# A change to a kernel

A Trainium2 kernel in raw Bass. Each change is traced through the code before it is run; then its result is given, and at the end why.

## The inputs

From the reference program:

~~~python
D_MODEL = 2048
BATCH = 1
SEQ = 256
DEPTH = 1
DEC_BATCH = 1
DEC_SEQ = 64
PAST_LEN = 128
CHUNK = 64
N_PAST_CHUNKS = 8
A_REACH = N_PAST_CHUNKS * CHUNK
HEAD_DIM = 128
H_A = 8
H_B = 8
W_A = H_A * HEAD_DIM
W_B = H_B * HEAD_DIM
REL_CLIP = 128
N_REL = 2 * REL_CLIP + 1
D_FF = 4 * D_MODEL
D_PLE = 256
Q_BLOCK = 128
RMS_EPS = 1e-6
D_IN = 3 * W_A + 3 * W_B + H_B + 2 * D_MODEL
SPLITS = [int(s) for s in np.cumsum([W_A, W_A, W_A, W_B, W_B, W_B, H_B, D_MODEL])]
SCALE = HEAD_DIM ** -0.5
NEG = -1e30
kernel_name = 'hybrid_chunkband_fox_stream_step'
_drawn_inputs = setup_inputs
def setup_inputs(seed: int = 0) -> dict:
    key = jax.random.key(seed)
    ks = jax.random.split(key, 32)
    f32 = jnp.float32
    la = min(A_REACH, PAST_LEN)
    def nrm(k, shape, scale=1.0):
        return jax.random.normal(k, shape, f32) * scale
    def gain(k, shape):
        return 1.0 + 0.05 * jax.random.normal(k, shape, f32)
    return {
        'x_prompt': nrm(ks[0], (BATCH, SEQ, D_MODEL)),
        'x_sample': nrm(ks[1], (DEC_BATCH, DEC_SEQ, D_MODEL)),
        'p_prompt': nrm(ks[2], (DEPTH, BATCH, SEQ, D_PLE)),
        'p_sample': nrm(ks[3], (DEPTH, DEC_BATCH, DEC_SEQ, D_PLE)),
        'cache_a_k': nrm(ks[4], (DEPTH, DEC_BATCH, la, H_A, HEAD_DIM)),
        'cache_a_v': nrm(ks[5], (DEPTH, DEC_BATCH, la, H_A, HEAD_DIM)),
        'cache_b_k': nrm(ks[6], (DEPTH, DEC_BATCH, PAST_LEN, H_B, HEAD_DIM)),
        'cache_b_v': nrm(ks[7], (DEPTH, DEC_BATCH, PAST_LEN, H_B, HEAD_DIM)),
        'cache_b_logf': jax.nn.log_sigmoid(3.0 + nrm(ks[8], (DEPTH, DEC_BATCH, PAST_LEN, H_B))),
        'g_mix': gain(ks[9], (DEPTH, D_MODEL)),
        'w_in': nrm(ks[10], (DEPTH, D_MODEL, D_IN), D_MODEL ** -0.5),
        'b_f': 3.0 + 0.5 * jax.random.normal(ks[11], (DEPTH, H_B), f32),
        'rel_bias': nrm(ks[12], (DEPTH, H_A, N_REL), 0.1),
        'w_a_proj': nrm(ks[13], (DEPTH, W_A, D_MODEL), W_A ** -0.5),
        'w_b_proj': nrm(ks[14], (DEPTH, W_B, D_MODEL), W_B ** -0.5),
        'w_o': nrm(ks[15], (DEPTH, D_MODEL, D_MODEL), D_MODEL ** -0.5),
        'g_mlp': gain(ks[16], (DEPTH, D_MODEL)),
        'w_up': nrm(ks[17], (DEPTH, D_MODEL, D_FF), D_MODEL ** -0.5),
        'w_down': nrm(ks[18], (DEPTH, D_FF, D_MODEL), D_FF ** -0.5),
        'g_ple': gain(ks[19], (DEPTH, D_MODEL)),
        'w_ple_gate': nrm(ks[20], (DEPTH, D_MODEL, D_MODEL), D_MODEL ** -0.5),
        'w_ple_proj': nrm(ks[21], (DEPTH, D_PLE, D_MODEL), D_PLE ** -0.5),
        'g_final': gain(ks[22], (D_MODEL,)),
    }
def setup_inputs(seed=0):
    import zlib
    import numpy as np
    out = dict(_drawn_inputs(seed))
    spreads = {}
    factors = {'cache_b_logf': 20.643, 'rel_bias': 7.67, 'g_ple': 22.38}
    for name, (base, spread) in spreads.items():
        noise = np.random.default_rng([zlib.crc32(name.encode()), seed]).standard_normal(out[name].shape)
        drawn = base * np.exp(spread * noise) if base else spread * noise
        out[name] = __import__('jax').numpy.asarray(drawn.astype(out[name].dtype))
    for name, factor in factors.items():
        out[name] = (out[name] * factor).astype(out[name].dtype)
    return out
~~~

## The kernel

This version passes the check below. Parts that the changes do not touch are left out, as marked.

~~~python
import numpy as np
import concourse.bass as bass
from concourse import mybir
F32 = mybir.dt.float32
F32R = mybir.dt.float32r
ALU = mybir.AluOpType
ACT = mybir.ActivationFunctionType
AX_X = mybir.AxisListType.X
P = 128
D_MODEL = 2048
HEADS = 8
HD = 128
PAST = 128
NEW = 64
SEQ = 256
TOK = NEW + SEQ
KEYS = PAST + TOK
KB = D_MODEL // P
D_FF = 4 * D_MODEL
QUARTERS = D_FF // D_MODEL
D_PLE = 256
CHUNK = 64
SLAB_KB = 8
SLAB = SLAB_KB * P
SLOTS = 4
EPS = 1e-6
SCALE = HD ** -0.5
NEG = -1e30
REL_CLIP = 128
BIAS_ROW = 384
S0, S1 = 0, PAST + NEW
P0, P1, P2 = S1, S1 + P, S1 + P + SEQ
UNITS = 2 * HEADS
T_UNIT = 0
T_MERGE = T_UNIT + 3 * UNITS
T_OUT = T_MERGE + 3 * KB
T_FF = T_OUT + KB
T_PLE = T_FF + QUARTERS * 2 * KB
T_GATE = T_PLE + 2
T_END = T_GATE + KB
MIX, MLP, PLE, FINAL = range(4)
HEAD = 3
HEAD_SLABS = [2 * t for t in range(HEAD)] + [2 * t + 1 for t in range(HEAD)]
HEAD_BANKS = (2, 3, 0)
X_CHUNKS = ((0, 2), (2, 2), (4, 4), (8, 4), (12, 4))
WF_STEP = 24
WF_LOW = 32
WF_COLS = WF_STEP * (KB - 1) + P
Y_ROWS = ((0, 0, P), (P, 0, P), (TOK - P, P - (TOK - 2 * P), TOK - 2 * P))
Y_BLOCKS = 4
Y_PIECES = tuple((rows, group) for group in range(KB // Y_BLOCKS) for rows in range(len(Y_ROWS)))
Y_BANKS = (0, 1, 2, 3, 7, 4 + T_GATE % 2, 4 + (T_GATE + KB - 1) % 2)
class Panel:
    def __init__(self, first, stride=0, turn=0):
        self.first, self.stride, self.turn = first, stride, turn
        self.half = first % 2
    def plus(self, n):
        return Panel(self.first + n, self.stride, self.turn)
    def count(self, per=1, add=0):
        fixed = per * self.first + add
        return fixed + self.turn * (per * self.stride) if self.stride else fixed
    def loads(self):
        fixed = 16 * (self.first // 2 + 1)
        return fixed + self.turn * (8 * self.stride) if self.stride else fixed
class Unit:
    def __init__(self, head, mixer):
        self.head, self.mixer = head, mixer
    def count(self, per=1, add=0):
        return self.head * (2 * per) + (per * self.mixer + add)
def hybrid_layer(nc, io):
    from contextlib import ExitStack
    with ExitStack() as ctx:
        def sb(name, shape, dt=F32):
            return ctx.enter_context(nc.sbuf_tensor(name, shape, dt))
        def sem(name):
            return ctx.enter_context(nc.semaphore(name))
        def under(name, shape, dt=F32):
            guard = nc.sbuf_tensor(name, shape, dt)
            t = guard.__enter__()
            guard.__exit__(None, None, None)
            return t
# ... lines 82 to 92 left out
        wf_raw = under("wf_raw", [P, KB * HEADS])
        m_lo = sb("m_lo", [P, KB * TOK], F32R)
        gains = sb("gains", [P, 4 * KB])
        b_f = sb("b_f", [HEADS, 1])
# ... lines 97 to 121 left out
        banks = ctx.enter_context(nc.psum_tensor("banks", [P, 8, 512], F32))
        SCORES, SAMPLE, VALUES, TURNED = 4, 5, 6, 7
        SUMS = VALUES
        GATE_BANK = 4
        FORGET = SAMPLE
        o_acc = banks[:, SAMPLE, S1:S1 + TOK]
        bias_rows = nc.dram_tensor("bias_rows", [HEADS, P, 2 * P], F32).ap()
        f_rows = nc.dram_tensor("f_rows", [HEADS, KEYS], F32).ap()
        def blk(t, n, count=1):
            return t[:, bass.ds(n * TOK, count * TOK)]
        def tm(n, count=1):
            return tmp[:, n * TOK:(n + count) * TOK]
        def squares(c):
            return ple_part[:, c * 4 * TOK:(c + 1) * 4 * TOK]
        def gain(which, n):
            return gains[:, bass.ds(n + which * KB, 1)]
        def f32(ap):
            return ap.bitcast(F32)
        def wf_part(low):
            first = WF_LOW * low
            pieces = wf[:, first:first + WF_STEP * (KB - 1) + HEADS]
            return bass.AP(tensor=pieces.tensor, offset=pieces.offset, ap=[pieces.ap[0], [WF_STEP, KB], [1, HEADS]])
        wf_blocks = wf_raw[:, :].rearrange("p (k c) -> p k c", c=HEADS)
        s_slab = [sem(f"slab_loaded{i}") for i in range(SLOTS)]
        s_whi = sem("slab_hi_ready")
        s_wlo = sem("slab_lo_ready")
        s_mul = sem("slab_multiplied")
        s_acc = sem("acc_read")
        s_x = [sem(f"x_chunk_loaded{i}") for i in range(len(X_CHUNKS))]
        s_first = sem("first_quarter_loaded")
        s_first_hi = sem("first_quarter_hi_ready")
        s_first_lo = sem("first_quarter_lo_ready")
        s_wf = sem("forget_weights_loaded")
        s_wf_hi = sem("forget_weights_hi_ready")
        s_wf_lo = sem("forget_weights_lo_ready")
        s_flow = sem("forget_low_rows_copied")
        s_facc = sem("forget_logits_read")
        s_small = sem("gains_loaded")
        s_forget = sem("forget_inputs_loaded")
        s_h = sem("h_loaded")
        s_const = sem("constants_ready")
        s_zero = sem("pads_zeroed")
        s_eps = sem("eps_ready")
        s_xhi = sem("x_hi_ready")
        s_xlo = sem("x_split")
        s_ohi = sem("o_hi_ready")
        s_olo = sem("o_split")
        s_mhi = sem("m_hi_ready")
        s_mlo = sem("m_split")
        s_sq = sem("square_ready")
        s_ssq = sem("square_sum_ready")
        s_sqp = sem("square_sums_cleared")
        s_sqa = sem("x_squares_scalar")
        s_sqd = sem("x_squares_added")
        s_sum = sem("token_sum_ready")
        s_row_root = sem("row_roots_ready")
        s_row_rstd = sem("row_rstd_ready")
        s_turned_y = sem("piece_turned")
        s_scaled = [sem("piece_scaled_scalar"), sem("piece_scaled_vector")]
        s_gated = [sem(f"last_block_gated{i}") for i in range(4)]
        s_root = sem("root_ready")
        s_rstd = sem("rstd_ready")
        s_fdve = sem("forget_step_vector")
        s_fact = sem("forget_step_scalar")
        s_fst = sem("forget_sums_stored")
        s_brow = sem("bias_rows_stored")
        s_ld = [sem(f"unit_inputs_loaded{m}") for m in range(2)]
        s_kv = [sem(f"kv_stored{m}") for m in range(2)]
        s_decay = sem("decay_ready")
        s_bias = [sem(f"bias_ready{m}") for m in range(2)]
        s_score = sem("scores_ready")
        s_logit = sem("logits_ready")
        s_max = sem("max_ready")
        s_exp = sem("exp_ready")
        s_inv = sem("inverse_sum_ready")
        s_prob = sem("probs_ready")
        s_vcopy = sem("value_rows_ready")
        s_turn = sem("probs_turned")
        s_tcopy = sem("turned_probs_ready")
        s_pv = sem("attended")
        s_gate = sem("gate_ready")
        s_branch = sem("branch_a_gated")
        s_merged = sem("merged_ready")
        s_p = sem("p_loaded")
        s_sqr = sem("hidden_squared")
        s_pread = sem("ple_part_read")
        s_plep = sem("ple_gated")
        s_hfin = sem("h_final_ready")
        s_hg = sem("h_gained")
        s_out = sem("outputs_stored")
        s_stored = sem("y_stored")
        s_pass = sem("wait_passed")
        def acc_count(t, add=1):
            return t.count(1, add - (2 if t.first >= T_GATE else 0))
        def token_half(t, half):
            return t[:, half * (TOK // 2):(half + 1) * (TOK // 2)]
        def y_piece(n, at_bank):
            rows, group = Y_PIECES[n]
            first, at, count = Y_ROWS[rows]
            cols = slice(group * Y_BLOCKS * P, (group + 1) * Y_BLOCKS * P)
            if at_bank:
                return banks[at:at + count, Y_BANKS[n % len(Y_BANKS)], 0:Y_BLOCKS * P]
            return y_rows[at:at + count, rows * D_MODEL + cols.start:rows * D_MODEL + cols.stop]
        def by_engine(n, e):
            return (n + 1 - e) // 2
        def after(eng, s, value):
            if not isinstance(value, int) or value > 0:
                eng.wait_ge(s, value)
        def stand(eng, s, value):
            eng.wait_ge(s, value)
            eng.sem_inc(s_pass, 1)
        block = ctx.enter_context(nc.Block())
        @block.sync
        def _(sp):
            def load_x(c):
                first, blocks = X_CHUNKS[c]
                cols = slice(first * TOK, (first + blocks) * TOK)
                sp.dma_start(h[:, cols], io["x_t"][:, cols]).then_inc(s_x[c], 16)
            def load_slab(s, slot):
                sp.dma_start(w_raw[:, slot, :], s).then_inc(s_slab[slot], 16)
            w = io["w_slabs"]
            sp.dma_start(gains[:, :], io["gains"]).then_inc(s_small, 16)
            for c in range(3):
                load_x(c)
            load_slab(w[1], 1)
            load_slab(w[2], 2)
            for c in range(3, len(X_CHUNKS)):
                load_x(c)
            load_slab(w[3], 3)
            slabs = 2 * T_END
            first = SLOTS + (slabs - SLOTS) % SLOTS
            for s in range(SLOTS, first):
                sp.wait_ge(s_wlo, s - SLOTS + 1)
                load_slab(w[s], s % SLOTS)
            with sp.Fori(0, (slabs - first) // SLOTS) as i:
                for j in range(SLOTS):
                    s = first + j
                    split = sp.snap(i * SLOTS + (s - SLOTS + 1))
                    sp.wait_ge(s_wlo, split)
                    load_slab(w[bass.ds(i * SLOTS + s, 1)].rearrange("a p n -> (a p) n"), s % SLOTS)
            for n, (rows, group) in enumerate(Y_PIECES):
                first, at, count = Y_ROWS[rows]
                cols = slice(group * Y_BLOCKS * P, (group + 1) * Y_BLOCKS * P)
                sp.wait_ge(s_scaled[n % 2], by_engine(n + 1, n % 2))
                sp.dma_start(io["y"][first + P - count if at else first:first + P, cols], y_piece(n, False)).then_inc(s_stored, 16)
            sp.wait_ge(s_stored, 16 * len(Y_PIECES))
        @block.tensor
        def _(pe):
            def multiply(t, hi, lo, ready=None, value=None, bank_read=False, second=None, between=None, base=0):
                pe_bank = base + t.half
                if bank_read:
                    pe.wait_ge(s_acc, t.first - 1)
                for half in range(2):
                    if half and between:
                        between()
                    pe.wait_ge(s_wlo, t.count(2, half + 1))
                    slot = 2 * t.half + half
                    for kk in range(SLAB_KB):
                        k = half * SLAB_KB + kk
                        if k == KB - 1 and ready:
                            pe.wait_ge(ready, value)
                        bank = pe_bank if second is None or half == 0 else second
                        out = banks[:, bank, 0:TOK]
                        ws = slice(kk * P, (kk + 1) * P)
                        xs = slice(k * TOK, (k + 1) * TOK)
                        lo_k, hi_k = (0, KB - 1) if second is None else (half * SLAB_KB, half * SLAB_KB + SLAB_KB - 1)
                        nc.tensor.matmul(out, w_hi[:, slot, ws], hi[:, xs], start=k == lo_k, stop=False)
                        nc.tensor.matmul(out, w_hi[:, slot, ws], lo[:, xs], start=False, stop=False)
                        mm = nc.tensor.matmul(out, w_lo[:, slot, ws], hi[:, xs], start=False, stop=k == hi_k)
                    mm.then_inc(s_mul, 1)
            def token_sums(n, value):
                pe.wait_ge(s_ssq, value)
                nc.tensor.matmul(banks[:, SUMS, 0:TOK], ones[:, :], ssq[:, :], start=True, stop=True).then_inc(s_sum, 1)
            def scores(u):
                m = u.mixer
                q, k, v = q_t[m], k_t[m], v_t[m]
                pe.wait_ge(s_acc, u.count(3, T_UNIT + 3))
                pe.wait_ge(s_ld[m], u.head * 80 + 80)
                after(pe, s_logit, u.count(2))
                after(pe, s_olo, u.count())
                after(pe, s_vcopy, u.count())
                nc.tensor.matmul(banks[:, SCORES, 0:P], q[:, NEW:NEW + P], k[:, S1:S1 + P], start=True, stop=True)
                nc.tensor.matmul(banks[:, SCORES, P:P + SEQ], q[:, NEW + P:TOK], k[:, S1:KEYS], start=True, stop=True)
                nc.tensor.matmul(banks[:, SAMPLE, S0:S1], q[:, 0:P], k[:, 0:S1], start=True, stop=True)
                for j in range(3):
                    tr = nc.tensor.transpose(banks[:, VALUES, j * HD:(j + 1) * HD], v[:, j * P:(j + 1) * P], ident[:, :])
                tr.then_inc(s_score, 1)
            def turn(u):
                pe.wait_ge(s_prob, u.count(3, 3))
                after(pe, s_tcopy, u.count())
                b = banks[:, TURNED, :]
                nc.tensor.transpose(b[:, 0:P], probs[:, 0:P], ident[:, :])
                nc.tensor.transpose(b[:, NEW:NEW + P], probs[:, NEW:NEW + P], ident[:, :])
                nc.tensor.transpose(b[:, P:2 * P], probs[:, P0:P1], ident[:, :])
                nc.tensor.transpose(b[:, 2 * P:3 * P], probs[:, P1:P1 + P], ident[:, :])
                nc.tensor.transpose(b[:, 3 * P:4 * P], probs[:, P1 + P:P2], ident[:, :]).then_inc(s_turn, 1)
            def attend(u):
                pe.wait_ge(s_tcopy, u.count(1, 1))
                pe.wait_ge(s_vcopy, u.count(1, 1))
                pe.wait_ge(s_logit, u.count(2, 2))
                vc = v_cache[u.mixer]
                new, first, second = (v_rows[:, j * HD:(j + 1) * HD] for j in range(3))
                nc.tensor.matmul(o_acc[:, 0:NEW], vc[:, :], probs_t[:, 0:NEW], start=True, stop=False)
                nc.tensor.matmul(o_acc[:, 0:NEW], new, probs_t[:, NEW:P], start=False, stop=True)
                nc.tensor.matmul(o_acc[:, NEW:NEW + P], first, probs_t[:, P:2 * P], start=True, stop=True)
                nc.tensor.matmul(o_acc[:, NEW + P:TOK], first, probs_t[:, 2 * P:3 * P], start=True, stop=False)
                nc.tensor.matmul(o_acc[:, NEW + P:TOK], second, probs_t[:, 3 * P:4 * P], start=False, stop=True).then_inc(s_pv, 1)
            def mix_in(t, between=None, bank_read=False):
                multiply(t, x_hi, x_lo, between=between, bank_read=bank_read)
            def unit(t, before):
                mix_in(t)
                if before:
                    scores(before)
                mix_in(t.plus(1))
                mix_in(t.plus(2), between=(lambda: turn(before)) if before else None)
                if before:
                    attend(before)
            def merge(t, first=False):
                multiply(t, o_hi, o_lo, s_olo if first else None, UNITS, second=2 + t.half)
            def head_step(t, k, slot):
                out = banks[:, HEAD_BANKS[t], 0:TOK]
                ws, xs = slice(k % SLAB_KB * P, (k % SLAB_KB + 1) * P), slice(k * TOK, (k + 1) * TOK)
                nc.tensor.matmul(out, w_hi[:, slot, ws], x_hi[:, xs], start=k == 0, stop=False)
                nc.tensor.matmul(out, w_hi[:, slot, ws], x_lo[:, xs], start=False, stop=False)
                return nc.tensor.matmul(out, w_lo[:, slot, ws], x_hi[:, xs], start=False, stop=k == KB - 1)
            def forget_step(k):
                out, ws, xs = banks[:, FORGET, 0:TOK], slice(k * WF_STEP, k * WF_STEP + P), slice(k * TOK, (k + 1) * TOK)
                nc.tensor.matmul(out, wf[:, ws], x_hi[:, xs], start=k == 0, stop=False)
                nc.tensor.matmul(out, wf[:, ws], x_lo[:, xs], start=False, stop=k == KB - 1)
            pe.wait_ge(s_wf_lo, 1)
            for half in range(2):
                for t in range(HEAD):
                    s = half * HEAD + t
                    for k in range(half * SLAB_KB, (half + 1) * SLAB_KB):
                        if t == 0:
                            pe.wait_ge(s_xlo, k + 1)
                            forget_step(k)
                        if s == 0 and k == 0:
                            pe.wait_ge(s_first_lo, 1)
                        elif k % SLAB_KB == (SLAB_KB // 2 if s == 0 else 0):
                            pe.wait_ge(s_wlo, s + 1)
                        mm = head_step(t, k, s % SLOTS)
                    mm.then_inc(s_mul, 1)
                    if s == HEAD + 1:
                        pe.wait_ge(s_const, 3)
                        token_sums(0, 1)
            unit(Panel(T_UNIT + 3), Unit(0, 0))
            with pe.Fori(1, HEADS) as i:
                t = Panel(T_UNIT, 6, i)
                unit(t, Unit(i - 1, 1))
                unit(t.plus(3), Unit(i, 0))
            last = Unit(HEADS - 1, 1)
            mix_in(Panel(T_MERGE), between=lambda: scores(last))
            mix_in(Panel(T_MERGE + 1), between=lambda: turn(last))
            attend(last)
            merge(Panel(T_MERGE + 2), first=True)
            mix_in(Panel(T_MERGE + 3))
            mix_in(Panel(T_MERGE + 4))
            merge(Panel(T_MERGE + 5))
            with pe.Fori(1, KB // 2) as i:
                t = Panel(T_MERGE, 6, i)
                for j in (0, 3):
                    mix_in(t.plus(j))
                    mix_in(t.plus(j + 1))
                    merge(t.plus(j + 2))
            with pe.Fori(0, KB // 2) as i:
                for j in range(2):
                    multiply(Panel(T_OUT + j, 2, i), m_hi, m_lo, None if j else s_mlo, KB)
            def up(t, first=False):
                multiply(t, x_hi, x_lo, s_xlo if first else None, 2 * KB)
            def down(t, quarter):
                multiply(t, o_hi, o_lo, None if t.half == (T_FF + 1) % 2 else s_olo, quarter * KB + 2 * KB)
            up(Panel(T_FF), first=True)
            token_sums(1, 1 + KB)
            up(Panel(T_FF + 1))
            with pe.Fori(1, KB // 2) as i:
                for j in range(2):
                    up(Panel(T_FF + j, 2, i))
            with pe.Fori(0, KB // 2) as i:
                for j in range(2):
                    down(Panel(T_FF + KB + j, 2, i), 0)
            with pe.Fori(1, QUARTERS) as quarter:
                with pe.Fori(0, KB // 2) as i:
                    for j in range(2):
                        up(Panel(T_FF + j, 2, quarter * KB + i))
                with pe.Fori(0, KB // 2) as i:
                    for j in range(2):
                        down(Panel(T_FF + KB + j, 2, quarter * KB + i), quarter)
            pe.wait_ge(s_mlo, KB + 2)
            for s in range(4):
                pe.wait_ge(s_wlo, 2 * T_PLE + s + 1)
                if s == 1:
                    pe.wait_ge(s_acc, T_PLE)
                after(pe, s_pread, s - 1)
                for n in range(4):
                    out = banks[:, 4 * (1 - s % 2) + n, 0:TOK]
                    for k in range(2):
                        b = 2 * n + k
                        slot = (2 * T_PLE + s) % SLOTS
                        ws, xs = slice(b * P, (b + 1) * P), slice(k * TOK, (k + 1) * TOK)
                        nc.tensor.matmul(out, w_hi[:, slot, ws], m_hi[:, xs], start=k == 0, stop=False)
                        nc.tensor.matmul(out, w_hi[:, slot, ws], m_lo[:, xs], start=False, stop=False)
                        mm = nc.tensor.matmul(out, w_lo[:, slot, ws], m_hi[:, xs], start=False, stop=k == 1)
                mm.then_inc(s_mul, 1)
            def gate(t, between=None):
                multiply(t, x_hi, x_lo, between=between, base=GATE_BANK)
# ... lines 428 to 433 left out
            def turn_piece(n):
                rows, group = Y_PIECES[n]
                first = Y_ROWS[rows][0]
                for j in range(Y_BLOCKS):
                    block = group * Y_BLOCKS + j
                    src = h[:, block * TOK + first:block * TOK + first + P]
                    tr = nc.tensor.transpose(banks[:, Y_BANKS[n % len(Y_BANKS)], j * P:(j + 1) * P], src, ident[:, :])
                tr.then_inc(s_turned_y, 1)
            ready_pieces = len(Y_BANKS) - 1
# ... lines 443 to 448 left out
            for rows, (first, at, count) in enumerate(Y_ROWS):
                out = banks[:, SUMS, rows:rows + 1]
                nc.tensor.matmul(out, ssq[:, first:first + P], ones[:, 0:1], start=True, stop=False)
                mm = nc.tensor.matmul(out, sq[:, first:first + P], ones[:, 0:1], start=False, stop=True)
            mm.then_inc(s_sum, 1)
            for n in range(ready_pieces, len(Y_PIECES)):
# ... lines 455 to 463 left out
        def _(act):
            def split_weights(t, halves=(0, 1)):
                for half in halves:
                    slot = 2 * t.half + half
                    act.wait_ge(s_slab[slot], t.loads())
                    after(act, s_mul, t.count(2, half - SLOTS + 1))
                    nc.scalar.activation(w_hi[:, slot, :], w_raw[:, slot, :], ACT.Copy).then_inc(s_whi, 1)
            def split_slab(s):
                act.wait_ge(s_slab[s % SLOTS], 16 * (s // SLOTS + 1))
                after(act, s_mul, s - SLOTS + 1)
                nc.scalar.activation(w_hi[:, s % SLOTS, :], w_raw[:, s % SLOTS, :], ACT.Copy).then_inc(s_whi, 1)
            def root(n):
                act.wait_ge(s_sum, n)
                nc.scalar.activation(mean[:, :], banks[:, SUMS, 0:TOK], ACT.Sqrt, bias=eps[:, :], scale=1.0 / D_MODEL).then_inc(s_root, 1)
            def ready_root():
                nc.scalar.activation(unused[:, :], ones[:, 0:1], ACT.Sqrt)
            def load_unit(u):
# ... lines 481 to 484 left out
                def head(t):
                    return t[bass.ds(i, 1)].rearrange("a p n -> (a p) n")
# ... lines 487 to 491 left out
                else:
                    after(act, s_bias[1], i * 3)
                    act.dma_start(f_keys[:, :], f_rows[bass.ds(i, 1), :].broadcast_to([P, KEYS])).then_inc(s_ld[1], 16)
                    act.dma_start(f_query[:, 1:3], bass.AP(tensor=f_rows.tensor, offset=i * KEYS + S1,
                                                           ap=[[1, P], [P, 2]]),
                                  allow_slow_non_contiguous=True).then_inc(s_ld[1], 16)
                    act.dma_start(f_query[0:NEW, 0:1], bass.AP(tensor=f_rows.tensor, offset=i * KEYS + PAST,
                                                               ap=[[1, NEW], [1, 1]]),
                                  allow_slow_non_contiguous=True).then_inc(s_ld[1], 16)
                act.dma_start(k_t[m][:, 0:PAST], head(io["k_cache_t"][m])).then_inc(s_ld[m], 16)
                act.dma_start(v_cache[m][:, :], head(io["v_cache"][m])).then_inc(s_ld[m], 16)
            def store_kv(u):
                m, i = u.mixer, u.head
                act.wait_ge(s_acc, u.count(3, T_UNIT + 3))
                for j, src in ((0, k_t[m][:, PAST:KEYS]), (1, v_t[m][:, NEW:NEW + TOK])):
                    out = io["kv_t"][2 * m + j][bass.ds(i, 1)].rearrange("a p n -> (a p) n")
                    act.dma_start(out, src).then_inc(s_kv[m], 16)
            def exps(u):
                act.wait_ge(s_score, u.count(1, 1))
                after(act, s_pv, u.count())
                nc.scalar.activation(v_rows[:, :], banks[:, VALUES, 0:3 * HD], ACT.Copy).then_inc(s_vcopy, 1)
                after(act, s_inv, u.count())
                for n, (rows, c, a, b) in enumerate(((P, 1, P0, P1), (P, 2, P1, P2), (NEW, 0, S0, S1))):
                    act.wait_ge(s_max, u.count(3, n + 1))
                    nc.scalar.activation(probs[0:rows, a:b], probs[0:rows, a:b], ACT.Exp, bias=neg_max[0:rows, c:c + 1],
                                         accum_out=exp_sum[0:rows, c:c + 1]).then_inc(s_exp, 1)
            def copy_turned(u):
                act.wait_ge(s_turn, u.count(1, 1))
                after(act, s_pv, u.count())
                nc.scalar.activation(probs_t[:, :], banks[:, TURNED, :], ACT.Copy).then_inc(s_tcopy, 1)
            def split_output(u):
                stand(act, s_pv, u.count(1, 1))
                nc.scalar.activation(blk(o_hi, u.head + HEADS * u.mixer), o_acc, ACT.Copy).then_inc(s_ohi, 1)
            act.dma_start(wf_raw[:, :], io["w_forget"]).then_inc(s_wf, 16)
            quarter_cols = SLAB // 2
# ... lines 527 to 536 left out
            for c, (first, blocks) in enumerate(X_CHUNKS):
                act.wait_ge(s_x[c], 16)
                for n in range(first, first + blocks):
                    nc.scalar.activation(blk(x_hi, n), blk(h, n), ACT.Copy, scale=gain(MIX, n)).then_inc(s_xhi, 1)
                if c == 0:
                    act.wait_ge(s_first, 16)
# ... lines 543 to 550 left out
            def square(c):
                nc.scalar.activation(squares(c), blk(h, 4 * c, 4), ACT.Square).then_inc(s_sqa, 1)
            square(0)
            square(1)
# ... lines 555 to 566 left out
            act.wait_ge(s_mul, HEAD + 1)
            nc.scalar.activation(tm(5)[0:HEADS], banks[WF_LOW:WF_LOW + HEADS, FORGET, 0:TOK], ACT.Copy).then_inc(s_flow, 1)
            act.wait_ge(s_brow, 16)
            load_unit(Unit(0, 0))
# ... lines 571 to 589 left out
            def unit(t, before, this):
                split_weights(t.plus(2))
                load_unit(this)
                store_kv(before)
                exps(before)
                split_weights(t.plus(3))
                split_weights(t.plus(4), (0,))
                copy_turned(before)
                split_weights(t.plus(4), (1,))
                split_output(before)
# ... lines 600 to 603 left out
            def sigmoid(t, src, dst):
                act.wait_ge(s_acc, acc_count(t))
                nc.scalar.activation(tm(dst), tm(src), ACT.Sigmoid).then_inc(s_gate, 1)
            def merged(n):
                stand(act, s_merged, n + 1)
                nc.scalar.activation(blk(m_hi, n), tm(4), ACT.Copy).then_inc(s_mhi, 1)
            def merge(t, n):
                split_weights(t.plus(2))
                sigmoid(t, 0, 1)
                split_weights(t.plus(3))
                sigmoid(t.plus(1), 2, 3)
                split_weights(t.plus(4))
                merged(n)
# ... lines 617 to 639 left out
            def residual(t, n, which):
                stand(act, s_acc, acc_count(t))
                nc.scalar.activation(blk(x_hi, n), blk(h, n), ACT.Copy, scale=gain(which, n)).then_inc(s_xhi, 1)
            with act.Fori(0, KB // 2) as i:
                for j in range(2):
# ... lines 645 to 647 left out
            def hidden(t, number, n):
                split_weights(t.plus(2))
                stand(act, s_sqr, number + 1)
                nc.scalar.activation(blk(o_hi, n), tm(1), ACT.Copy).then_inc(s_ohi, 1)
            act.wait_ge(s_mul, 2 * T_FF)
            act.wait_ge(s_xlo, 2 * KB)
# ... lines 654 to 657 left out
            act.wait_ge(s_sqr, 1)
            nc.scalar.activation(blk(o_hi, 0), tm(1), ACT.Copy).then_inc(s_ohi, 1)
            act.wait_ge(s_p, 16)
            nc.scalar.activation(m_hi[:, 0:2 * TOK], tm(4, 2), ACT.Copy).then_inc(s_mhi, 1)
# ... lines 662 to 684 left out
            for s in range(4):
                act.wait_ge(s_mul, 2 * T_PLE + s + 1)
                g = 4 * (1 - s % 2)
                nc.scalar.activation(ple_part[:, s * 4 * TOK:(s + 1) * 4 * TOK].rearrange("p (n t) -> p n t", n=4),
                                     banks[:, g:g + 4, 0:TOK], ACT.Copy).then_inc(s_pread, 1)
                split_weights(Panel(T_PLE + 2 + s // 2), (s % 2,))
            root(3)
            def gate(t, n, ahead):
                if ahead:
                    split_weights(t.plus(2))
                sigmoid(t, 0, 1)
                stand(act, s_sq, n + (2 * KB + 1))
                nc.scalar.activation(blk(h, n), blk(h, n), ACT.Copy, scale=gain(FINAL, n)).then_inc(s_hg, 1)
            with act.Fori(0, KB // 2 - 1) as i:
                for j in range(2):
                    gate(Panel(T_GATE + j, 2, i), i * 2 + j, True)
            gate(Panel(T_GATE + KB - 2), KB - 2, False)
            for part in range(2):
                act.wait_ge(s_gated[0], part + 1)
                nc.scalar.activation(token_half(tm(1), part), token_half(tm(0), part), ACT.Sigmoid).then_inc(s_gated[1], 1)
            ready_root()
            act.wait_ge(s_sum, 4)
            nc.scalar.activation(mean[:, 0:len(Y_ROWS)], banks[:, SUMS, 0:len(Y_ROWS)], ACT.Sqrt, bias=eps[:, :],
                                 scale=1.0 / D_MODEL).then_inc(s_row_root, 1)
            act.wait_ge(s_gated[3], 2)
            nc.scalar.activation(blk(h, KB - 1), blk(h, KB - 1), ACT.Copy, scale=gain(FINAL, KB - 1)).then_inc(s_hg, 1)
            act.wait_ge(s_row_rstd, 1)
            for n in range(0, len(Y_PIECES), 2):
                rows = Y_PIECES[n][0]
                first, at, count = Y_ROWS[rows]
                act.wait_ge(s_turned_y, n + 1)
                nc.scalar.activation(y_piece(n, False), y_piece(n, True), ACT.Copy, scale=rstd[at:at + count, rows:rows + 1]).then_inc(s_scaled[0], 1)
            act.wait_ge(s_out, 16 * 3)
        @block.vector
        def _(dve):
            def split_weights(t, halves=(0, 1)):
                for half in halves:
                    slot = 2 * t.half + half
                    dve.wait_ge(s_whi, t.count(2, half + 1))
                    nc.vector.tensor_tensor(w_lo[:, slot, :], w_raw[:, slot, :], f32(w_hi[:, slot, :]), ALU.subtract).then_inc(s_wlo, 1)
            def summed(t, base=0):
                dve.wait_ge(s_mul, t.count(2, 2))
                return banks[:, base + t.half, 0:TOK]
            def inverse_rms(n):
                dve.wait_ge(s_root, n)
                nc.vector.reciprocal(rstd[:, :], mean[:, :]).then_inc(s_rstd, 1)
                dve.wait_ge(s_rstd, n)
            def split_input(n, which, number):
                dve.wait_ge(s_xhi, number + 1)
                nc.vector.scalar_tensor_tensor(out=blk(x_lo, n), in0=blk(h, n), scalar=gain(which, n), in1=f32(blk(x_hi, n)),
                                               op0=ALU.mult, op1=ALU.subtract).then_inc(s_xlo, 1)
            def evacuate(t, u, what, acc=None):
                acc = summed(t) if acc is None else acc
                m = u.mixer
                after(dve, s_score, u.count(1, -1))
                if what == 0:
                    nc.vector.scalar_tensor_tensor(out=q_t[m][:, :], in0=acc, scalar=SCALE, in1=rstd[:, :],
                                                   op0=ALU.mult, op1=ALU.mult).then_inc(s_acc, 1)
                    return
                after(dve, s_kv[m], u.head * 32)
                out = k_t[m][:, PAST:KEYS] if what == 1 else v_t[m][:, NEW:NEW + TOK]
                nc.vector.tensor_tensor(out, acc, rstd[:, :], ALU.mult).then_inc(s_acc, 1)
            def logits(u):
                m = u.mixer
                dve.wait_ge(s_score, u.count(1, 1))
                dve.wait_ge(s_bias[m], u.head * (2 + m) + (2 + m))
                after(dve, s_turn, u.count())
                nc.vector.tensor_tensor(probs[:, P0:P2], banks[:, SCORES, 0:P2 - P0], bias[m][:, P0:P2], ALU.add).then_inc(s_logit, 1)
                nc.vector.tensor_tensor(probs[0:NEW, S0:S1], banks[0:NEW, SAMPLE, S0:S1], bias[m][0:NEW, S0:S1], ALU.add).then_inc(s_logit, 1)
                for n, (rows, c, a, b) in enumerate(((P, 1, P0, P1), (P, 2, P1, P2), (NEW, 0, S0, S1))):
                    if n != 1:
                        dve.wait_ge(s_logit, u.count(2, 1 + (n == 2)))
                    nc.vector.tensor_reduce(neg_max[0:rows, c:c + 1], probs[0:rows, a:b], AX_X, ALU.max, negate=True).then_inc(s_max, 1)
            def invert(u):
                dve.wait_ge(s_exp, u.count(3, 3))
                after(dve, s_prob, u.count(3))
                nc.vector.reciprocal(inv_sum[:, :], exp_sum[:, :]).then_inc(s_inv, 1)
            def split_output(u):
                dve.wait_ge(s_ohi, u.count(1, 1))
                n = u.head + HEADS * u.mixer
                nc.vector.tensor_tensor(blk(o_lo, n), o_acc, f32(blk(o_hi, n)), ALU.subtract).then_inc(s_olo, 1)
            def split_slab(s):
                dve.wait_ge(s_whi, s + 1)
                nc.vector.tensor_tensor(w_lo[:, s % SLOTS, :], w_raw[:, s % SLOTS, :], f32(w_hi[:, s % SLOTS, :]), ALU.subtract).then_inc(s_wlo, 1)
            nc.vector.memset(exp_sum[:, :], 1.0).then_inc(s_zero, 1)
            nc.vector.memset(eps[:, :], EPS).then_inc(s_eps, 1)
            nc.vector.memset(f32(wf[:, :]), 0.0).then_inc(s_zero, 1)
            dve.wait_ge(s_small, 16)
            dve.wait_ge(s_wf_hi, 1)
            nc.vector.tensor_tensor(wf_part(1), wf_blocks, f32(wf_part(0)), ALU.subtract).then_inc(s_wf_lo, 1)
            quarter_cols = SLAB // 2
            for c, (first, blocks) in enumerate(X_CHUNKS):
                for n in range(first, first + blocks):
                    split_input(n, MIX, n)
                if c == 0:
                    dve.wait_ge(s_first_hi, 1)
                    nc.vector.tensor_tensor(w_lo[:, 0, 0:quarter_cols], w_raw[:, 0, 0:quarter_cols], f32(w_hi[:, 0, 0:quarter_cols]),
                                            ALU.subtract).then_inc(s_first_lo, 1)
                elif c == 1:
                    dve.wait_ge(s_whi, 1)
                    nc.vector.tensor_tensor(w_lo[:, 0, quarter_cols:SLAB], w_raw[:, 0, quarter_cols:SLAB], f32(w_hi[:, 0, quarter_cols:SLAB]),
                                            ALU.subtract).then_inc(s_wlo, 1)
                elif c == 2:
                    split_slab(1)
                    split_slab(2)
            split_slab(3)
            dve.wait_ge(s_sqa, 2)
            nc.vector.tensor_tensor(squares(0), squares(0), squares(1), ALU.add).then_inc(s_sqd, 1)
            split_slab(4)
            dve.wait_ge(s_sqa, 4)
            nc.vector.tensor_tensor(squares(2), squares(2), squares(3), ALU.add).then_inc(s_sqd, 1)
            dve.wait_ge(s_sqd, 2)
            nc.vector.tensor_tensor(squares(0), squares(0), squares(2), ALU.add).then_inc(s_sqd, 1)
            split_slab(5)
            dve.wait_ge(s_sqd, 3)
            nc.vector.tensor_tensor(blk(ple_part, 0, 2), blk(ple_part, 0, 2), blk(ple_part, 2, 2), ALU.add).then_inc(s_sqd, 1)
            dve.wait_ge(s_sqd, 4)
            nc.vector.tensor_tensor(ssq[:, :], blk(ple_part, 0), blk(ple_part, 1), ALU.add).then_inc(s_ssq, 1)
            split_weights(Panel(3))
            inverse_rms(1)
            def head_sum(t):
                dve.wait_ge(s_mul, HEAD + t + 1)
                return banks[:, HEAD_BANKS[t], 0:TOK]
            lf = [tm(n)[0:HEADS] for n in range(6)]
            dve.wait_ge(s_flow, 1)
            nc.vector.tensor_tensor(lf[4], banks[0:HEADS, FORGET, 0:TOK], lf[5], ALU.add).then_inc(s_facc, 1)
            dve.wait_ge(s_facc, 1)
            nc.vector.tensor_tensor(lf[0], lf[4], rstd[0:HEADS, :], ALU.mult).then_inc(s_facc, 1)
            dve.wait_ge(s_xlo, KB)
            dve.wait_ge(s_ssq, 1)
            for m in range(2):
                nc.vector.memset(v_t[m][:, 0:NEW], 0.0).then_inc(s_zero, 1)
            nc.vector.memset(probs[NEW:P, S0:S1], 0.0).then_inc(s_zero, 1)
            evacuate(Panel(T_UNIT), Unit(0, 0), 0, head_sum(0))
            evacuate(Panel(T_UNIT + 1), Unit(0, 0), 1, head_sum(1))
            split_weights(Panel(4), (0,))
            evacuate(Panel(T_UNIT + 2), Unit(0, 0), 2, head_sum(2))
            def step(ins, n):
                ins.then_inc(s_fdve, 1)
                dve.wait_ge(s_fdve, n)
            dve.wait_ge(s_facc, 2)
            dve.wait_ge(s_forget, 32)
            step(nc.vector.tensor_scalar(lf[1], lf[0], b_f[:, 0:1], None, ALU.add), 1)
            step(nc.vector.scalar_tensor_tensor(out=lf[2], in0=lf[1], scalar=-1.0, in1=lf[1], op0=ALU.mult, op1=ALU.max), 2)
            step(nc.vector.memset(sq[0:HEADS, 0:SEQ], 1.0), 3)
            dve.wait_ge(s_fact, 1)
            step(nc.vector.tensor_scalar(lf[4], lf[3], 1.0, None, ALU.add), 4)
            step(nc.vector.tensor_scalar(lf[0], lf[4], -1.0, None, ALU.add), 5)
            step(nc.vector.tensor_scalar(lf[2], lf[0], 1e-30, None, ALU.max), 6)
            step(nc.vector.reciprocal(lf[2], lf[2]), 7)
            split_weights(Panel(4), (1,))
            logits(Unit(0, 0))
            evacuate(Panel(T_UNIT + 3), Unit(0, 1), 0)
            split_weights(Panel(5), (0,))
            invert(Unit(0, 0))
# ... lines 840 to 855 left out
            def unit(t, before, this):
                evacuate(t, this, 0)
                split_weights(t.plus(2), (0,))
                logits(before)
                split_weights(t.plus(2), (1,))
                invert(before)
                evacuate(t.plus(1), this, 1)
                split_weights(t.plus(3))
                evacuate(t.plus(2), this, 2)
                split_weights(t.plus(4), (0,))
                split_output(before)
                split_weights(t.plus(4), (1,))
# ... lines 868 to 871 left out
            def gate_logits(t, dst, base=0):
                nc.vector.tensor_tensor(tm(dst), summed(t, base), rstd[:, :], ALU.mult).then_inc(s_acc, 1)
            def merge(t, n):
                acc = summed(t)
                dve.wait_ge(s_gate, n * 2 + 2)
                nc.vector.tensor_tensor(tm(4), acc, tm(1), ALU.mult).then_inc(s_branch, 1)
                nc.vector.tensor_tensor(tm(5), banks[:, 2 + t.half, 0:TOK], tm(3), ALU.mult).then_inc(s_acc, 1)
                dve.wait_ge(s_branch, n + 1)
                dve.wait_ge(s_acc, acc_count(t))
                nc.vector.tensor_tensor(tm(4), tm(4), tm(5), ALU.add).then_inc(s_merged, 1)
                dve.wait_ge(s_mhi, n + 1)
                nc.vector.tensor_tensor(blk(m_lo, n), tm(4), f32(blk(m_hi, n)), ALU.subtract).then_inc(s_mlo, 1)
            def merge_all(t, n):
                gate_logits(t, 0)
                split_weights(t.plus(2))
                gate_logits(t.plus(1), 2)
                split_weights(t.plus(3))
                merge(t.plus(2), n)
                split_weights(t.plus(4))
# ... lines 891 to 907 left out
            def add_to_h(t, n):
                nc.vector.tensor_tensor(blk(h, n), summed(t), blk(h, n), ALU.add).then_inc(s_acc, 1)
            dve.wait_ge(s_h, 16)
            with dve.Fori(0, KB // 2) as i:
# ... lines 912 to 916 left out
            def hidden(t, number, n):
                acc = summed(t)
                nc.vector.scalar_tensor_tensor(out=tm(0), in0=acc, scalar=0.0, in1=rstd[:, :],
                                               op0=ALU.max, op1=ALU.mult).then_inc(s_acc, 1)
                dve.wait_ge(s_ohi, number + (UNITS + 1))
                nc.vector.tensor_tensor(blk(o_lo, n), tm(1), f32(blk(o_hi, n)), ALU.subtract).then_inc(s_olo, 1)
            inverse_rms(2)
            hidden(Panel(T_FF), 0, 0)
            split_weights(Panel(T_FF + 2))
            dve.wait_ge(s_mhi, KB + 1)
            nc.vector.tensor_tensor(m_lo[:, 0:2 * TOK], tm(4, 2), f32(m_hi[:, 0:2 * TOK]), ALU.subtract).then_inc(s_mlo, 2)
            hidden(Panel(T_FF + 1), 1, 1)
            split_weights(Panel(T_FF + 3))
# ... lines 930 to 965 left out
            def gate(t, n, ahead):
                gate_logits(t, 0, GATE_BANK)
                if ahead:
                    split_weights(t.plus(2))
                dve.wait_ge(s_gate, n + (2 * KB + 1))
                nc.vector.tensor_tensor(tm(2), tm(1), blk(ple_part, n), ALU.mult).then_inc(s_plep, 1)
                dve.wait_ge(s_plep, n + 1)
                nc.vector.tensor_tensor(blk(h, n), blk(h, n), tm(2), ALU.add).then_inc(s_hfin, 1)
            dve.wait_ge(s_pread, 4)
            with dve.Fori(0, KB // 2 - 1) as i:
                for j in range(2):
                    gate(Panel(T_GATE + j, 2, i), i * 2 + j, True)
            gate(Panel(T_GATE + KB - 2), KB - 2, False)
            acc = summed(Panel(T_GATE + KB - 1), GATE_BANK)
# ... lines 980 to 982 left out
            for part in range(2):
                dve.wait_ge(s_gated[1], part + 1)
                nc.vector.tensor_tensor(token_half(tm(2), part), token_half(tm(1), part), token_half(blk(ple_part, n), part), ALU.mult).then_inc(s_gated[2], 1)
                dve.wait_ge(s_gated[2], part + 1)
                nc.vector.tensor_tensor(token_half(blk(h, n), part), token_half(blk(h, n), part), token_half(tm(2), part), ALU.add).then_inc(s_plep, 1)
                dve.wait_ge(s_plep, KB + part)
                if part == 0:
                    dve.wait_ge(s_ssq, 3 * KB)
                nc.vector.tensor_tensor(token_half(sq, part), token_half(blk(h, n), part), token_half(blk(h, n), part), ALU.mult).then_inc(s_gated[3], 1)
            dve.wait_ge(s_row_root, 1)
            nc.vector.reciprocal(rstd[:, 0:len(Y_ROWS)], mean[:, 0:len(Y_ROWS)]).then_inc(s_row_rstd, 1)
            dve.wait_ge(s_row_rstd, 1)
            for n in range(1, len(Y_PIECES), 2):
                rows = Y_PIECES[n][0]
                first, at, count = Y_ROWS[rows]
                dve.wait_ge(s_turned_y, n + 1)
                nc.vector.tensor_scalar(y_piece(n, False), y_piece(n, True), rstd[at:at + count, rows:rows + 1], None, ALU.mult).then_inc(s_scaled[1], 1)
        @block.gpsimd
        def _(pool):
# ... lines 1002 to 1022 left out
            def normalise(u):
                stand(pool, s_inv, u.count(1, 1))
                for rows, c, a, e in ((P, 1, P0, P1), (P, 2, P1, P2), (NEW, 0, S0, S1)):
                    nc.gpsimd.tensor_scalar(probs[0:rows, a:e], probs[0:rows, a:e], inv_sum[0:rows, c:c + 1], None, ALU.mult).then_inc(s_prob, 1)
# ... lines 1027 to 1035 left out
            def add_squares(done, ready, value, blocks=KB):
                pool.wait_ge(s_sum, done + 1)
                nc.gpsimd.memset(ssq[:, :], 0.0).then_inc(s_sqp, 1)
                pool.wait_ge(s_sqp, cleared[done])
                with pool.Fori(0, blocks) as n:
                    stand(pool, s_ssq, n + (done * KB + 1))
                    stand(pool, ready, n + value)
                    nc.gpsimd.tensor_tensor(sq[:, :], blk(h, n), blk(h, n), ALU.mult).then_inc(s_sq, 1)
                    pool.wait_ge(s_sq, n + (done * KB + 1))
                    nc.gpsimd.tensor_tensor(ssq[:, :], ssq[:, :], sq[:, :], ALU.add).then_inc(s_ssq, 1)
# ... lines 1046 to 1053 left out
def slabs_of(w):
    rows, cols = w.shape
    s = w.reshape(rows // SLAB, SLAB_KB, P, cols // P, P).transpose(3, 0, 2, 1, 4)
    return s.reshape(cols // P, rows // SLAB, P, SLAB)
def kernel(**inputs):
    import concourse.bacc as bacc
# ... lines 1060 to 1065 left out
    def put(first, panels):
        slabs[2 * first:2 * first + 2 * len(panels)] = panels.reshape(-1, P, SLAB)
# ... lines 1068 to 1083 left out
    def by_block(sample, prompt):
        t = np.concatenate([sample.reshape(NEW, -1), prompt.reshape(SEQ, -1)], 0)
        return np.ascontiguousarray(t.T.reshape(-1, P, TOK).transpose(1, 0, 2).reshape(P, -1))
# ... lines 1087 to 1110 left out
    io = {n: nc.dram_tensor("in_" + n, v.shape, F32, kind="ExternalInput").ap() for n, v in arrays.items()}
    io |= {n: nc.dram_tensor("out_" + n, s, F32, kind="ExternalOutput").ap() for n, s in outputs.items()}
# ... lines 1113 to 1119 left out
    def prompt(t):
        return np.ascontiguousarray(t[NEW:])[None, None]
    def sample(t):
        return np.ascontiguousarray(t[0:NEW])[None, None]
    def band(j):
        return np.concatenate([rolled[j], kv[j][0:NEW]], 0)[None, None]
# ... lines 1126 to 1129 left out
~~~

## The check

Each version is built for the chip and then run in the instruction-level simulator with its race detector on. The run must end, and the outputs must be finite and agree with the reference within bounds. A version can fail by a data race, a semaphore race, a deadlock, NaN or inf, wrong values, a read of memory that it has not written, or a refusal by the build. The simulator fills memory that was never written with NaN and refuses most reads of bytes that still belong to an earlier tile. The race detector takes semaphore waits and drains, with what follows from them, as order. Queue order serves between TensorE's matmuls and transposes, except in the row-tile case below; on another engine it does not order a compute instruction's write after an earlier compute instruction's read, whatever the distance. It also counts as data races, when nothing orders them, two engines on one PSUM bank and 32-partition quadrant, reads included; two matmuls from different row tiles of one tiling mode into one bank and quadrant; and two Pool instructions in which different Q7 cores both read or both write the same 16 partitions, the cores being counted from each operand's start partition. A wait on an engine's compute instruction covers its earlier compute instructions. Most reads of SBUF or PSUM bytes last written under another tensor's name are refused, padding included.

## Change 1, to the kernel above

~~~diff
--- before.py
+++ after.py
@@ -210,6 +210,7 @@
         s_hg = sem("h_gained")
         s_out = sem("outputs_stored")
         s_stored = sem("y_stored")
+        s_idle = sem("idle_operand_cleared")
         s_pass = sem("wait_passed")
         def acc_count(t, add=1):
             return t.count(1, add - (2 if t.first >= T_GATE else 0))
@@ -348,6 +349,9 @@
                 out, ws, xs = banks[:, FORGET, 0:TOK], slice(k * WF_STEP, k * WF_STEP + P), slice(k * TOK, (k + 1) * TOK)
                 nc.tensor.matmul(out, wf[:, ws], x_hi[:, xs], start=k == 0, stop=False)
                 nc.tensor.matmul(out, wf[:, ws], x_lo[:, xs], start=False, stop=k == KB - 1)
+            pe.wait_ge(s_idle, 1)
+            for cols in (512,) * 13 + (256,) * 4:
+                nc.tensor.matmul(banks[:, TURNED, 0:cols], m_lo[:, 0:P], m_lo[:, 0:cols], start=True, stop=True)
             pe.wait_ge(s_wf_lo, 1)
             for half in range(2):
                 for t in range(HEAD):
@@ -766,6 +770,7 @@
             def split_slab(s):
                 dve.wait_ge(s_whi, s + 1)
                 nc.vector.tensor_tensor(w_lo[:, s % SLOTS, :], w_raw[:, s % SLOTS, :], f32(w_hi[:, s % SLOTS, :]), ALU.subtract).then_inc(s_wlo, 1)
+            nc.vector.memset(f32(m_lo[:, 0:512]), 0.0).then_inc(s_idle, 1)
             nc.vector.memset(exp_sum[:, :], 1.0).then_inc(s_zero, 1)
             nc.vector.memset(eps[:, :], EPS).then_inc(s_eps, 1)
             nc.vector.memset(f32(wf[:, :]), 0.0).then_inc(s_zero, 1)
~~~

### Trace

1. Hunks, in order.
 - Hunk 1 adds the semaphore `s_idle`.
 - Hunk 2 adds, on TensorE, `pe.wait_ge(s_idle, 1)` and 17 matmuls ahead of the forget and head steps. They read `m_lo[:, 0:P]` (stationary) and `m_lo[:, 0:cols]` (moving, 512 or 256 columns) and write `banks[:, TURNED, 0:cols]`, PSUM bank 7.
 - Hunk 3 adds, as the first VectorE instruction, a zero memset of `f32(m_lo[:, 0:512])`, incrementing `s_idle` by 1.

2. `s_idle`. The only printed increment is the memset's +1 and the only wait is for 1. VectorE needs nothing before its memset, so the wait is met at once: 0 becomes 1. No other increment can meet it. One more semaphore beside roughly ninety stays under the 256 on the core that the Trainium skill's overview gives, of which some are reserved. No deadlock and no semaphore race here.

3. Bank 7 and operand shapes. `TURNED` is 7; 512 fp32 columns are exactly one 2 KiB bank, which the skill's PSUM page sets as the limit for one matmul. The stationary operand is 128 by 128. Each of the 17 has `start=True, stop=True`, so nothing accumulates. Does another engine touch bank 7 at that time? The head uses `HEAD_BANKS = (2, 3, 0)`, `FORGET` is 5 and `SUMS` is 6. The first use of bank 7 by others is `turn`, a TensorE transpose, later in the same queue, and `copy_turned` waits on `s_turn`. So bank 7 is clear.

4. Operand type. `m_lo` is F32R, and the memset goes through `f32(...)`, the same form as `nc.vector.memset(f32(wf[:, :]), 0.0)`, whose tensor is likewise fed to matmul. Both matmul operands have the same dtype. Width: `m_lo` has `KB * TOK` = 16 * 320 = 5120 columns, so 0:512 is inside.

5. Who owns the bytes of `m_lo[:, 0:512]` at that time? The declarations read
 `wf_raw = under("wf_raw", [P, KB * HEADS])`
 `m_lo = sb("m_lo", [P, KB * TOK], F32R)`.
 `under` enters the guard and at once calls `guard.__exit__(None, None, None)`, so the space is released. The next `sb` is `m_lo`, which therefore takes it from the same start. `wf_raw` is 16 * 8 = 128 fp32 columns, 512 bytes per partition: it lies over `m_lo[:, 0:128]`. That is inside the memset's 512 columns, and equals the stationary operand `m_lo[:, 0:P]`.

6. Who writes `wf_raw`, and when? The first printed ScalarE action after its function definitions is `act.dma_start(wf_raw[:, :], io["w_forget"]).then_inc(s_wf, 16)`. No wait precedes it. VectorE's memset is its first instruction and also waits for nothing. Is there an edge between them? The memset increments only `s_idle`, which TensorE alone is seen to wait on; the DMA increments `s_wf`, which VectorE does not wait on before the memset. So neither write is ordered with the other: two writes to the same 512 bytes on all 128 partitions, a data race on every schedule.

7. The matmuls against the same DMA. TensorE waits for `s_idle` only, then reads `m_lo[:, 0:P]` seventeen times. The DMA may land between them; the skill's DMA page gives a fixed cost of about 2 µs, while thirteen cold 512-column matmuls alone take over 5 µs. `pe.wait_ge(s_wf_lo, 1)` stands after the added matmuls, so it does not help. This is a second race. Once the DMA has landed, such a read would also meet bytes last written under the name `wf_raw`, which is refused.

8. The reads of `wf_raw`. VectorE computes `wf_part(1)` from `wf_blocks` after `s_wf_hi`. If the memset landed after the DMA, the weights would be zero and last written under `m_lo`. With the memset landing first they are intact. The high split is in left-out lines 527-536, so its wait is not visible; the race of step 6 does not depend on it.

9. The later use of `m_lo`. `merge` writes `blk(m_lo, n)` long after, behind chains through `s_wf_lo` and TensorE's later products. The added reads precede those products in queue order, so nothing more is found there.

10. Weighing. The certain fault is the unordered pair, memset of `m_lo[:, 0:512]` and DMA into `wf_raw`, met when the second of the two writes occurs. A refused read under the wrong name can only follow once the DMA has written, when the pair is already complete. The forecast is a data race, with a refused read as the runner-up.

Verdict before the run: it fails with a data race (chance of passing: 4 in 100).

### Result

The version failed with a data race.

~~~text
RaceCondition: Single-core race (core 0)
WRITE(m_lo) without proper synchronization with prior op WRITE(wf_raw) that updates forget_weights_loaded to 16, but this WRITE only waited on forget_weights_loaded >= 0. The prior op is SDMA packets on HWDGE queue of Activation (qActDynamicHW) engines 0,1,2,3,4,5,6,7,8,9,10,11,12,13,14,15 (#0 on engine 0).
Prior Instruction I-2712 : ACT DMACopy out=[dt.float32@wf_raw_set:[[128, 128], [1, 128]]] in=[dt.float32@in_w_forget_set:[[128, 128], [1, 128]]] queue=qActDynamicHW mode=Copy oob_is_err=True cce_op=AluOpType.bypass single_packet=False ant_dge_precooked=True  update:S[forget_weights_loaded]+=16
Current Instruction I-3822 : DVE Memset out=[dt.float32@m_lo_set:[[5120, 128], [1, 512]]] mode=Const constant=0  update:S[idle_operand_cleared]++1
~~~

## Trying a fix

Steps 5 and 6 found it: I-3822, the added memset of `m_lo[:, 0:512]`, waited on `forget_weights_loaded` only for 0, while I-2712 fills the 128 columns of `wf_raw` on those bytes and brings it to 16. The idle operand needs columns that `wf_raw` does not cover.

~~~diff
--- before.py
+++ after.py
@@ -212,4 +212,5 @@
         s_stored = sem("y_stored")
         s_idle = sem("idle_operand_cleared")
+        idle = m_lo[:, KB * TOK - 512:KB * TOK]
         s_pass = sem("wait_passed")
         def acc_count(t, add=1):
@@ -352,5 +353,5 @@
             pe.wait_ge(s_idle, 1)
             for cols in (512,) * 13 + (256,) * 4:
-                nc.tensor.matmul(banks[:, TURNED, 0:cols], m_lo[:, 0:P], m_lo[:, 0:cols], start=True, stop=True)
+                nc.tensor.matmul(banks[:, TURNED, 0:cols], idle[:, 0:P], idle[:, 0:cols], start=True, stop=True)
             pe.wait_ge(s_wf_lo, 1)
             for half in range(2):
@@ -771,5 +772,5 @@
                 dve.wait_ge(s_whi, s + 1)
                 nc.vector.tensor_tensor(w_lo[:, s % SLOTS, :], w_raw[:, s % SLOTS, :], f32(w_hi[:, s % SLOTS, :]), ALU.subtract).then_inc(s_wlo, 1)
-            nc.vector.memset(f32(m_lo[:, 0:512]), 0.0).then_inc(s_idle, 1)
+            nc.vector.memset(f32(idle), 0.0).then_inc(s_idle, 1)
             nc.vector.memset(exp_sum[:, :], 1.0).then_inc(s_zero, 1)
             nc.vector.memset(eps[:, :], EPS).then_inc(s_eps, 1)
~~~

The operand moves to columns 4608 to 5119 of `m_lo`, clear of `wf_raw` in 0 to 127, so both the write pair and the matmul reads of step 7 lose their overlap. No space or count is added. Later writes of blocks 14 and 15 follow TensorE products behind the idle matmuls. The remaining risk is a left-out `under` tensor reaching these columns early, or a left-out early user of bank 7. Chance of passing: 88 in 100.

The patched version passed the check.

The pass confirms that columns 4608 to 5119 of `m_lo` are free for the early memset and the idle matmuls, and that bank 7 is too. The patch cures the fault by separating the bytes, adds no wait, and keeps all 17 matmuls with their widths. The forecast rightly left open what the left-out lines place there. No other printed place needs mending, and the patched version was not run on a chip.

## Why change 1 failed

The rule, from the check, is that two writes to the same bytes from different engines or from an engine and a DMA need an order that semaphore waits or drains give, whatever names the tensors carry. Before the change `m_lo` had no early writer: its first printed write comes in the merge phase, long after the forget weights were split. Those late writes stand behind the uses of `wf_raw` through semaphore waits, and that order made it safe for `wf_raw` to borrow the space.

On a chip a memset landing last would zero forget weights; the Trainium skill's architecture page calls unsynchronised access to the same memory a real hazard. How often that would happen is not run.

The trace in hindsight. The forecast before the run was right. Step 6 decided it, on the overlap found in step 5. Step 2's "roughly ninety" is loose: the printed `sem(` calls make 83 without `s_idle`. Step 7's second race, matmul reads of `m_lo[:, 0:P]` against the DMA, is not in the message; the patched version lacks it, since its operands start at column 4608. Step 8 leaned on the left-out split of `wf_raw` and said so. The pass settles for the simulator steps 3 and 4, bank 7 and the operand types; it settles step 9, the later use of `m_lo`, only for columns 4608 to 5119, which the patched version's idle operand covers.

To carry over. When an added early write borrows a buffer that is idle until later, check which released tensors share its bytes, and whether the new write is ordered against their loads, other writes and reads. Where it is not, either separate bytes will do, or an order that puts the new write and the reads of what it wrote all before those loads and other writes, or all behind them and the last of those reads.
